# A change to a kernel

A Trainium2 kernel in Tile. Each change is traced through the code before it is run; then its result is given, and at the end why.

## The reference

~~~python
import numpy as np
def setup_inputs():
    batch, seq, hidden, n_experts, expert_hidden = 16, 512, 512, 8, 2048
    return {
        "x": np.random.randn(batch, seq, hidden).astype(np.float32),
        "router_logits": np.random.randn(batch, seq, n_experts).astype(np.float32),
        "expert_weights": np.random.randn(n_experts, hidden, expert_hidden).astype(np.float32),
    }
def reference(x: np.ndarray, router_logits: np.ndarray,
              expert_weights: np.ndarray) -> np.ndarray:
    logits_max = np.max(router_logits, axis=-1, keepdims=True)
    probs = np.exp(router_logits - logits_max)
    probs = probs / np.sum(probs, axis=-1, keepdims=True)
    batch, seq, hidden = x.shape
    n_experts = expert_weights.shape[0]
    expert_hidden = expert_weights.shape[2]
    output = np.zeros((batch, seq, expert_hidden), dtype=np.float32)
    for e in range(n_experts):
        expert_out = np.matmul(x, expert_weights[e])
        output += probs[:, :, e:e+1] * expert_out
    return output.astype(np.float32)
import numpy as _np_drawn
_drawn = setup_inputs
def setup_inputs():
    _np_drawn.random.seed(117245765)
    return _drawn()
~~~

## The kernel

This version passes the check below.

~~~python
from collections import deque
from contextlib import ExitStack, contextmanager
import concourse.bass as bass
import concourse.tile as tile
from concourse import bass_utils, mybir
from concourse.bass import ds, ts
from concourse._compat import with_exitstack
@with_exitstack
def kernel_body(
    ctx: ExitStack,
    tc: tile.TileContext,
    x: bass.AP,
    router_logits: bass.AP,
    expert_weights: bass.AP,
    out: bass.AP,
):
    nc = tc.nc
    P = 128
    f16 = mybir.dt.float16
    f32 = mybir.dt.float32
    ADD, SUB, MUL = mybir.AluOpType.add, mybir.AluOpType.subtract, mybir.AluOpType.mult
    AX = mybir.AxisListType.X
    B, S, H = x.shape
    E, _, EH = expert_weights.shape
    T = B * S
    C = H // P
    HE = E // 2
    NB = 512
    NH = EH // 2
    WARM = 10
    HQ = 256
    NHQ = T // HQ
    NI = NHQ // 2
    assert E == 8 and C == 4 and NH == 2 * NB
    x_f = x.flatten_outer_dims()
    out_f = out.flatten_outer_dims()
    dram = ctx.enter_context(tc.tile_pool(name="dram", bufs=1, space=bass.MemoryType.DRAM))
    wpool = ctx.enter_context(tc.tile_pool(name="wpool", bufs=15))
    zpool = ctx.enter_context(tc.tile_pool(name="zpool", bufs=8))
    spool = ctx.enter_context(tc.tile_pool(name="spool", bufs=3))
    xpool = ctx.enter_context(tc.tile_pool(name="xpool", bufs=10))
    hpool = ctx.enter_context(tc.tile_pool(name="hpool", bufs=12))
    cpool = ctx.enter_context(tc.tile_pool(name="cpool", bufs=1))
    K8 = 2 * C
    BLOCKS = ((0, 0), (1, 0), (0, 1), (1, 1))
    def h_tile(shape, dtype):
        return hpool.tile(shape, dtype, name="h", tag="h")
    def half():
        return h_tile([P, NB], f32)
    tiny = cpool.tile([P, 1], f32, name="tiny")
    nc.vector.memset(tiny, 0.0)
    nc.scalar.activation(out=tiny, in_=tiny, func=mybir.ActivationFunctionType.Exp)
    with tc.tile_pool(name="psum0", bufs=1, space=bass.MemoryType.PSUM) as psum0:
        zero = h_tile([P, NB], f16)
        nc.vector.memset(zero, 0.0)
        every = psum0.tile([P, 8, NB], f32, name="every")
        for i in range(WARM):
            nc.tensor.matmul(every[:, i % 8, :], zero[:, 0:P], zero, start=True, stop=True)
    psum = ctx.enter_context(tc.tile_pool(name="psum", bufs=6, space=bass.MemoryType.PSUM))
    last = {}
    ordered = [False]
    def note(i):
        last[i.ins.engine] = i.ins
        if ordered[0]:
            tc.keep_in_program_order(i)
    def dve(i):
        last[i.ins.engine] = i.ins
        tc.keep_in_program_order(i)
    act = dve
    def tt(o, a, b, op):
        dve(nc.vector.tensor_tensor(out=o, in0=a, in1=b, op=op))
    @contextmanager
    def behind():
        with ExitStack() as stack:
            for i in list(last.values()):
                stack.enter_context(tc.issue_after(i))
            yield
    def sp(o, i):
        note(nc.sync.dma_start(out=o, in_=i))
    def pool(o, i, **how):
        note(nc.gpsimd.dma_start(out=o, in_=i, **how))
    def bank():
        return psum.tile([P, NB], f32, name="ps", tag="ps")
    def bank2():
        return psum.tile([P, NB], f32, name="pt", tag="pt", bufs=2)
    def mm(ps, z, w, start, stop):
        note(nc.tensor.matmul(ps, z, w, start=start, stop=stop, skip_group_check=True))
    stored = {}
    def new_w():
        return wpool.tile([P, K8, NB], f16, name="w", tag="w")
    def new_u():
        return zpool.tile([P, K8, HQ], f16, name="u", tag="u", bufs=1)
    def new_z():
        return zpool.tile([P, K8, HQ], f16, name="z", tag="z")
    def cast_w(q, kn, e, t, parts=1):
        k, n = kn
        for c in range(0, C, C // parts):
            pool(t[:, ds(c, C // parts), :],
                 expert_weights[(q // 10 - 1) * HE + 2 * k + e, ds(c * P, C * P // parts),
                                ds((q % 10 - 1) * NH + n * NB, NB)].rearrange("(c p) n -> p c n", p=P))
    def cast_block(q, kn, t=None, parts=1):
        t = new_w() if t is None else t
        for e in range(2):
            cast_w(q, kn, e, t[:, ds(e * C, C), :], parts if e == 0 else 1)
        return t
    def kept_w(what, kn):
        if (what, kn) not in stored:
            stored[what, kn] = dram.tile([P, K8, NB], f16, name="wd")
        return stored[what, kn]
    def fetch_w(what, kn):
        t = new_w()
        note(nc.scalar.dma_start(out=t, in_=stored[what, kn]))
        return t
    def inner_sums(b, t7=None):
        w = {1: b[0, 0], 2: b[1, 0], 3: b[1, 1], 7: t7 or b[0, 1]}
        def step(p, x, y):
            if p not in w:
                w[p] = new_w()
            tt(w[p], x, y, SUB)
        return w, {5: lambda: step(5, b[0, 1], b[0, 0]), 6: lambda: step(6, b[1, 1], w[5]),
                   4: lambda: step(4, b[1, 0], w[6]), 7: lambda: step(7, b[1, 1], b[0, 1])}
    def third_sums(w):
        t = new_w().rearrange("p (s c) (h n) -> p s c h n", s=2, h=2)
        t = {5: t[:, 0, :, 0], 6: t[:, 0, :, 1], 7: t[:, 1, :, 0], 4: t[:, 1, :, 1]}
        b = w.rearrange("p (k c) (h n) -> p k c h n", k=2, h=2)
        tt(t[5], b[:, 0, :, 1], b[:, 0, :, 0], SUB)
        tt(t[6], b[:, 1, :, 1], t[5], SUB)
        tt(t[7], b[:, 1, :, 1], b[:, 0, :, 1], SUB)
        tt(t[4], b[:, 1, :, 0], t[6], SUB)
        return {**t, 1: b[:, 0, :, 0], 2: b[:, 1, :, 0], 3: b[:, 1, :, 1]}
    def softmax(lg, J, pf):
        mx = h_tile([P, J], f32)
        dve(nc.vector.tensor_reduce(out=mx, in_=lg, axis=AX, op=mybir.AluOpType.max))
        tt(lg, lg, mx.unsqueeze(2).to_broadcast([P, J, E]), SUB)
        nc.scalar.activation(out=lg, in_=lg, func=mybir.ActivationFunctionType.Exp)
        sm = h_tile([P, J], f32)
        dve(nc.vector.tensor_reduce(out=sm, in_=lg, axis=AX, op=ADD))
        dve(nc.vector.reciprocal(out=sm, in_=sm))
        n = pf.shape[1]
        tt(pf, lg.rearrange("p j e -> p e j")[:, 0:n], sm.unsqueeze(1).to_broadcast([P, n, J]), MUL)
        return pf
    lg_f = router_logits.flatten_outer_dims()
    P1, P2, PQ = 0, HE, 2 * HE
    xs0 = new_w()
    ROWS = ("(p j) h -> p j h", "(j p) h -> p j h")
    def cast_x(j):
        pool(xs0[:, ds(j, 2), :], x_f[ds(j * HQ, HQ), :].rearrange(ROWS[j // 4], p=P))
    def load_lg0(t):
        rows = lg_f.rearrange("(q h) e -> q h e", h=2 * HQ)[ds(2 * t, 2), 0:HQ]
        tile_ = lg0[t].rearrange("p (q j) e -> p q j e", j=2)
        if t == 0:
            sp(tile_, rows.rearrange("q (p j) e -> p q j e", p=P))
        else:
            for q in range(2):
                sp(tile_[:, q], rows[q].rearrange("(j p) e -> p j e", p=P))
    lg0 = [cpool.tile([P, 4, E], f32, name=f"lg0_{t}") for t in range(2)]
    load_lg0(0)
    cast_x(0)
    cast_x(2)
    ident = cpool.tile([P, P], f16, name="ident")
    nc.vector.memset(ident, 1.0)
    nc.gpsimd.affine_select(out=ident, in_=ident, compare_op=mybir.AluOpType.is_equal, fill=0.0, base=0,
                            pattern=[[-1, P]], channel_multiplier=1)
    b11 = {kn: new_w() for kn in BLOCKS}
    with behind():
        for kn in BLOCKS[:3]:
            cast_block(11, kn, b11[kn], 2 if kn == (0, 0) else 1)
    cast_x(4)
    cast_x(6)
    cast_block(11, BLOCKS[3], b11[BLOCKS[3]])
    def early_p(t):
        if t == 0:
            return softmax(lg0[t], 4, cpool.tile([P, HE, 4], f16, name="ph0"))
        pf = softmax(lg0[t], 4, cpool.tile([P, HE, 4], f32, name="pf0"))
        odd = pf.rearrange("p e (q j) -> p e q j", j=2)[:, :, :, 1]
        tt(odd[:, 0:2], odd[:, 0:2], odd[:, 2:4], ADD)
        ph = cpool.tile([P, HE, 4], f16, name="ph1")
        dve(nc.vector.tensor_copy(ph, pf))
        return ph
    def diag(p):
        d = h_tile([P, 4, P], f16)
        tt(d, ident.unsqueeze(1).to_broadcast([P, 4, P]), p.to_broadcast([P, 4, P]), MUL)
        return d
    def evacuate(o, ps, i):
        if i % 2:
            act(nc.scalar.copy(o, ps))
        else:
            dve(nc.vector.tensor_copy(o, ps))
    z0 = [zpool.tile([P, HE, C, P], f16, name="z", tag="z") for j in range(4)]
    ph0 = [early_p(0)]
    def diag_e(e):
        return diag(ph0[0][:, e].unsqueeze(2))
    def early_z0(e, d):
        for j in range(4):
            ps = bank()
            for c in range(C):
                mm(ps[:, ds(c * P, P)], xs0[:, j, ds(c * P, P)], d[:, j], c == 0, c == C - 1)
            evacuate(z0[j][:, e], ps.rearrange("p (c t) -> p c t", c=C), j)
    ones = cpool.tile([P, P], f16, name="ones")
    nc.vector.memset(ones, 1.0)
    xp1 = [[xpool.tile([P, C, HQ], f16, name=name, tag="x") for name in ("xT", "pT")] for t in range(2)]
    def diag_j(j):
        return diag(ph0[1][:, :, ds(j % 4, 1)])
    def early_xp1(j, d):
        t, rows = j // 2 - 2, ds(j % 2 * P, P)
        ps = (bank, bank2)[j % 2]()
        for c in range(C):
            mm(ps[:, ds(c * P, P)], xs0[:, j, ds(c * P, P)], ident, c == 0, c == C - 1)
        evacuate(xp1[t][0][:, :, rows], ps.rearrange("p (c t) -> p c t", c=C), 0)
        ps = (bank, bank2)[j % 2]()
        mm(ps, ones, d.rearrange("p e t -> p (e t)"), True, True)
        evacuate(xp1[t][1][:, :, rows], ps.rearrange("p (e t) -> p e t", e=HE), 1)
    R = 4
    J = HQ // R
    p_dram = dram.tile([NHQ, 3 * HE, HQ], f16, name="p_dram")
    lg_v = lg_f.rearrange("(h r j) e -> r h j e", r=R, j=J)
    lg_all = h_tile([P, J, E], f32)
    def load_logits():
        dve(nc.vector.memset(lg_all[:, 0, 0:1], 0.0))
        dve(nc.vector.memset(lg0[1][:, 0, 0:1], 0.0))
        load_lg0(1)
        for r in range(R):
            sp(lg_all[ds(r * NHQ, NHQ)], lg_v[r])
    def softmax_of_all():
        pf = softmax(lg_all, J, h_tile([P, E, J], f32))
        pq = h_tile([P, HE, J], f32)
        tt(pq, pf[:, 0:HE], pf[:, HE:E], ADD)
        low = ds(P // 2, P // 2)
        pv = pf.rearrange("p (s e) j -> p s e j", s=2)[low]
        tt(pv[:, :, 0:2], pv[:, :, 0:2], pv[:, :, 2:4], ADD)
        tt(pq[low, 0:2], pq[low, 0:2], pq[low, 2:4], ADD)
        ph = h_tile([P, 3 * HE, J], f16)
        act(nc.scalar.copy(ph[:, 0:E], pf))
        act(nc.scalar.copy(ph[:, E:], pq))
        for r in range(R):
            sp(p_dram[:, :, ds(r * J, J)], ph[ds(r * NHQ, NHQ)])
    kept = [dram.tile([2, HQ, NB], f32, name=f"kept_{i}") for i in range(NI)]
    ds_ = [diag_e(0), diag_e(1)]
    early_z0(0, ds_[0])
    ds_.append(diag_e(2))
    load_logits()
    early_z0(1, ds_[1])
    for n in range(2):
        ps = [bank2() if n == 0 and j < 2 else bank() for j in range(4)]
        for e in range(HE):
            if n == 0 and e < 2:
                early_z0(e + 2, ds_[e + 2])
                if e == 0:
                    ds_.append(diag_e(3))
            if n == 0 and e == 2:
                ph0.append(early_p(1))
                ds_ = [diag_j(j) for j in range(4, 8)]
                softmax_of_all()
                w, sums = inner_sums(b11, new_w())
                third = {1: third_sums(w[1])}
            for c in range(C):
                for j in range(4):
                    mm(ps[j], z0[j][:, e, c], b11[e // 2, n][:, e % 2 * C + c, :],
                       e + c == 0, e == HE - 1 and c == C - 1)
            if n == 1:
                for j in ((4, 5), (6, 7), (), ())[e]:
                    early_xp1(j, ds_[j - 4])
                if e == 0:
                    sums[5]()
                elif e == 1:
                    third[5] = third_sums(w[5])
        for j in range(4):
            o = half()
            act(nc.scalar.copy(o, ps[j]))
            sp(kept[j // 2][n].rearrange("(p j) m -> j p m", j=2)[j % 2], o)
    ordered[0] = True
    SLOT = 1.73
    STEPS = (1, 5, 6, 2, 7, 3, 4)
    HP = HQ // 2
    LAG = 0.3
    queue = deque()
    clock = {"pe": 0.0, "dve": 0.0}
    class Task:
        def __init__(self, cost, make):
            self.cost, self.make, self.done = cost, make, False
        def run(self):
            self.done = True
            clock["dve"] += self.cost
            self.make()
    def flush(task):
        while task is not None and not task.done:
            queue.popleft().run()
    def need(task):
        if task is not None and not task.done:
            flush(task)
            clock["pe"] = max(clock["pe"], clock["dve"])
    def later(cost, make, first=False):
        t = Task(cost, make)
        (queue.appendleft if first else queue.append)(t)
        return t
    def slack(slot=SLOT, lag=LAG):
        clock["dve"] = max(clock["dve"], clock["pe"])
        clock["pe"] += slot
        while queue and clock["dve"] < clock["pe"] - lag:
            queue.popleft().run()
    def evacuated(cost=0.69):
        clock["dve"] = max(clock["dve"], clock["pe"]) + cost
    x_dram = {}
    class XBlock:
        by_hook = False
        def __init__(self, h, tile_=None):
            self.h, self.t, self.xs, self.new = h, tile_, None, tile_ is not None
        def begin(self):
            if self.t is None and self.h in x_dram:
                self.t = xpool.tile([P, C, HQ], f16, name="xT", tag="x")
                sp(self.t, x_dram[self.h])
            elif self.t is None:
                self.xs = xpool.tile([P, HQ // P, H], f16, name="xs", tag="x")
                pool(self.xs, x_f[ds(self.h * HQ, HQ), :].rearrange("(j p) h -> p j h", p=P))
        def finish(self):
            if self.xs is not None:
                self.t = xpool.tile([P, C, HQ], f16, name="xT", tag="x")
                for j in range(HQ // P):
                    note(nc.sync.dma_start_transpose(out=self.t[:, :, ds(j * P, P)], in_=self.xs[:, j, :]))
                self.xs, self.new = None, True
        def store(self):
            if self.new:
                x_dram[self.h] = dram.tile([P, C, HQ], f16, name=f"x_{self.h}")
                sp(x_dram[self.h], self.t)
                self.new = False
    class PBlock:
        by_hook = False
        def __init__(self, h, first, tile_=None):
            self.h, self.first, self.t = h, first, tile_
        def begin(self):
            if self.t is None:
                self.t = xpool.tile([P, HE, HQ], f16, name="pT", tag="x")
                sp(self.t, p_dram[self.h, ds(self.first, HE), :].partition_broadcast(P))
        def finish(self):
            pass
        store = finish
    def times(z, k, xb, pb):
        tt(z.rearrange("p (e c) t -> p e c t", e=2), xb.t.unsqueeze(1).to_broadcast([P, 2, C, HQ]),
           pb.t[:, ds(2 * k, 2)].unsqueeze(2).to_broadcast([P, 2, C, HQ]), MUL)
    class Left:
        def __init__(self, xb, pb, less=None, of=None, kept=None):
            self.xb, self.pb, self.less, self.of, self.kept = xb, pb, less, of, kept
            self.t, self.task, self.s2, self.i = [None, None], {}, None, None
        def make(self, k):
            if self.of is not None:
                need(self.of.task[k])
            t = self.t[k] = new_z()
            times(t, k, self.xb, self.pb)
            if self.less is not None:
                u = new_u()
                times(u, k, *self.less)
                tt(t, t, u, SUB)
            if self.of is not None:
                tt(t, self.of.t[k], t, SUB)
            if self.kept is not None:
                tt(t, t, self.kept.t[:, ds(k * K8, K8), :], SUB)
        def queue_make(self, k):
            cost = 1.22 + (2.45 if self.less is not None else 0) + (0 if self.of is None and self.kept is None else 1.23)
            self.task[k] = later(cost, lambda: self.make(k))
        def queue_s2(self):
            def make():
                self.s2 = spool.tile([P, K8, HP], f16, name="d", tag="d")
                tt(self.s2, self.t[0][:, :, ds(HP, HP)], self.t[0][:, :, ds(0, HP)], SUB)
            self.task["s2"] = later(0.69, make)
        def queue_i(self):
            def make():
                self.i = new_z()
                two = "p k (h t) -> p h k t"
                tt(self.i.rearrange(two, h=2), self.t[1].rearrange(two, h=2),
                   self.s2.unsqueeze(1).to_broadcast([P, 2, K8, HP]), SUB)
            self.task["i"] = later(1.22, make)
        def op(self, p):
            need(self.task[{1: 0, 5: 0, 6: "s2", 2: 1, 4: 1, 3: "i", 7: "i"}[p]])
            if p == 6:
                return self.s2
            t, i = {1: (self.t[0], 0), 5: (self.t[0], 1), 2: (self.t[1], 0), 4: (self.t[1], 1),
                    3: (self.i, 0), 7: (self.i, 1)}[p]
            return t[:, :, ds(i * HP, HP)]
    z_dram = {}
    class ZBlock:
        by_hook = False
        def __init__(self, q):
            self.q, self.t = q, None
        def begin(self):
            self.t = new_w().rearrange("p k (two t) -> p (k two) t", two=2)
            sp(self.t, z_dram[self.q])
        def finish(self):
            pass
        store = finish
    class Thirds:
        def __init__(self, a, b, weights, room=None):
            self.a, self.b, self.weights, self.room = a, b, weights, room
            self.s, self.task = {}, None
        def make(self, p):
            e0, e1 = ds(0, C), ds(C, C)
            a, b = self.a.t[0], self.b.t[0]
            if self.room is not None and p == 5:
                t = self.room().rearrange("p (s c) (two t) -> p s c two t", s=2, two=2)
                self.places = {p: t[:, i // 2, :, i % 2] for i, p in enumerate((5, 6, 3, 7))}
            x, y, op = {5: (b[:, e0], b[:, e1], ADD), 6: (5, a[:, e0], SUB),
                        3: (a[:, e1], 6, SUB), 7: (a[:, e0], b[:, e0], SUB)}[p]
            o = h_tile([P, C, HQ], f16) if self.room is None else self.places[p]
            tt(o, *(self.s[v] if isinstance(v, int) else v for v in (x, y)), op)
            self.s[p] = o
        def queue(self):
            self.a.queue_make(0)
            self.b.queue_make(0)
            for p in (5, 6, 3, 7):
                self.task = later(0.69, lambda p=p: self.make(p))
            for left in (self.a, self.b):
                left.queue_s2()
            for left in (self.a, self.b):
                left.queue_make(1)
        def op(self, p, part):
            need(self.task)
            a, b = self.a.t[0], self.b.t[0]
            z = {1: a[:, 0:C], 2: a[:, C:K8], 4: b[:, C:K8]}.get(p)
            return (self.s[p] if z is None else z)[:, :, ds(part * HP, HP)]
    class Right:
        def __init__(self, w=None, tasks=None):
            self.w, self.task = w, tasks or {}
        def build(self, b):
            self.w, sums = inner_sums(b)
            return sums
        def queue_sum(self, sums, p, first=False):
            def make():
                flush(self.task.get({6: 5, 7: 5, 4: 6}.get(p)))
                sums[p]()
            self.task[p] = later(2.29, make, first)
        def op(self, p):
            need(self.task.get(p))
            return self.w[p]
    class Twos:
        def __init__(self, a, b, weights):
            self.a, self.b, self.weights, self.s, self.task = a, b, weights, {}, None
        def make(self):
            e0, e1 = ds(0, C), ds(C, C)
            a, b = (left.t[1][:, :, ds(0, HP)] for left in (self.a, self.b))
            t = new_z().rearrange("p (s c) (two t) -> p s c two t", s=2, two=2)
            for i, (p, x, y, op) in enumerate(((5, b[:, e0], b[:, e1], ADD), (6, 5, a[:, e0], SUB),
                                               (3, a[:, e1], 6, SUB), (7, a[:, e0], b[:, e0], SUB))):
                self.s[p] = t[:, i // 2, :, i % 2]
                tt(self.s[p], *(self.s[v] if isinstance(v, int) else v for v in (x, y)), op)
        def queue(self):
            self.task = later(1.68, self.make)
        def op(self, r):
            need(self.task)
            if r in self.s:
                return self.s[r]
            left = self.b if r == 4 else self.a
            return left.op(2)[:, ds(0 if r == 1 else C, C), :]
    TN = {2: (0, 0), 3: (0, 1), 4: (1, 0), 7: (1, 1)}
    class Product:
        def __init__(self, right, left, sink, base=None, steps=STEPS):
            self.right, self.left, self.sink, self.base, self.steps = right, left, sink, base, steps
            self.loads, self.banks, self.o = [], {}, {}
            self.apart = self.two = False
        def step(self, p):
            b = "q" if p in (5, 3) else "b" if p == 2 else "x"
            if p in (1, 5):
                self.banks[b] = (bank if p == 1 else bank2)()
            z, w = self.left.op(p), self.right.op(p)
            for k in range(K8):
                mm(self.banks[b], z[:, k, :], w[:, k, :], p in (1, 5) and k == 0, k == K8 - 1)
        def post(self, p):
            x, q, b = (self.banks.get(n) for n in "xqb")
            if self.base is not None:
                self.post_on_base(p, x, q, b)
            else:
                self.post_alone(p, x, q, b)
            if p in TN:
                self.sink(TN[p], self.o[TN[p]])
        def post_alone(self, p, x, q, b):
            o = self.o
            if p == 1 and self.two:
                o[0, 0] = half()
                act(nc.scalar.copy(o[0, 0], x))
            elif p == 1:
                self.banks["b"] = bank()
                act(nc.scalar.copy(self.banks["b"], x))
            elif p in (5, 6):
                tn = (1, 1) if p == 5 else (0, 1)
                o[tn] = half()
                act(nc.scalar.copy(o[tn], q if p == 5 else x))
            elif p in (2, 4):
                if TN[p] not in o:
                    o[TN[p]] = half()
                act(nc.scalar.copy(o[TN[p]], b if p == 2 else x))
            else:
                evacuated()
                tt(o[TN[p]], x if p == 7 else q, o[TN[p]], ADD)
        def post_on_base(self, p, x, q, b):
            o = self.o
            tn = {1: (0, 0), 5: (1, 1), 6: (0, 1)}.get(p) or TN[p]
            first = tn not in o
            base = self.base(tn) if first else o[tn]
            if first:
                o[tn] = half() if self.apart else base
            if p == 2:
                act(nc.scalar.copy(o[tn], b))
                return
            evacuated()
            if p == 1:
                self.banks["b"] = bank()
                tt(self.banks["b"], x, base, ADD)
            else:
                tt(o[tn], q if p in (5, 3) else x, base, ADD)
    KEPT_Z = 14
    ND = 7
    ON_BASE = 14
    def out_rows(q, odd, cols, tn):
        t, n = tn
        return out_f[ds((2 * q + odd) * HQ + t * HP, HP), ds(cols * NH + n * NB, NB)]
    def to_out(q, odd, cols, **how):
        return lambda tn, o: pool(out_rows(q, odd, cols, tn), o, **how)
    class Base:
        def __init__(self, source):
            self.source, self.t = source, {}
        def fetch(self, tn):
            self.t[tn] = half()
            sp(self.t[tn], self.source(tn))
        def __call__(self, tn):
            return self.t[tn]
    INNER = ((0, 0), (1, 1), (0, 1), (1, 0))
    stages = []
    hooks, late, wait_for = {}, {}, {}
    def at(stage, slot, make):
        hooks.setdefault((stage, slot), []).append(make)
    def add(*products):
        stages.append(products)
        return len(stages) - 1
    right = {r: Right() for r in (2, 5, 6, 7, 4, 3)}
    right[1] = Right(w, {p: Task(2.29, sums[p]) for p in (6, 7, 4)})
    lefts, xs, ps_, bases = {}, {}, {}, {}
    def xblock(h):
        if h not in xs:
            xs[h] = XBlock(h)
        return xs[h]
    def left_of(r, q, fresh=True):
        a, b = 2 * q, 2 * q + 1
        if r == 1:
            pt = PBlock(a, P1, xp1[q - 2][1] if q in (2, 3) else None)
            if q in (2, 3):
                xs[a] = XBlock(a, xp1[q - 2][0])
            return Left(xblock(a), pt), [xblock(a), pt]
        if r in (2, 4):
            h, pt = (a, PBlock(a, P2)) if r == 2 else (b, PBlock(b, P2))
            return Left(xblock(h), pt), [xblock(h), pt]
        if r == 5:
            pt = PBlock(b, PQ)
            return Left(xblock(b), pt), [xblock(b), pt]
        if r == 6:
            pt = PBlock(a, P1)
            return Left(xblock(a), pt, of=lefts[5, q]), [xblock(a), pt]
        if r == 3 and q < KEPT_Z:
            pt, kept_z = PBlock(a, P2), ZBlock(q)
            return Left(xblock(a), pt, kept=kept_z), [xblock(a), pt, kept_z]
        pa, pb = PBlock(a, P1 if r == 7 else PQ), PBlock(b, P1 if r == 7 else PQ)
        return Left(xblock(a), pa, (xblock(b), pb)), [xblock(a), pa, xblock(b), pb]
    def kept_rows(q):
        return lambda tn: kept[q][tn[1], ds(tn[0] * HP, HP), :]
    def product(r, q, **how):
        left, loads = left_of(r, q)
        lefts[r, q] = left
        p = None
        if r == 1:
            def sink(tn, o):
                pool(kept_rows(q)(tn), o)
            p = Product(right[1], left, sink)
        elif r == 2:
            if q >= ON_BASE:
                bases[2, q] = Base(kept_rows(q))
            p = Product(right[2], left, to_out(q, 0, 0), bases.get((2, q)))
        elif r == 5:
            bases[6, q] = m1 = Base(kept_rows(q))
            m1.task = {}
            p = Product(right[5], left, to_out(q, 1, 0))
        elif r == 6:
            m1 = bases[6, q]
            def base(tn):
                need(m1.task[tn])
                return m1.t[tn]
            p = Product(right[6], left, to_out(q, 0, 1), base)
        elif r == 7:
            base = bases[7, q] = Base(lambda tn: out_rows(q, 0, 1, tn))
            p = Product(right[7], left, to_out(q, 1, 1), base)
        elif r == 4:
            p = Product(right[4], left, to_out(q, 1, 0, accum_op=ADD), products[7, q].o.__getitem__)
        else:
            p = Product(right[3], left, to_out(q, 0, 1, accum_op=ADD), **how)
        p.loads = loads
        products[r, q] = p
        return p
    products = {}
    def start_loads(stage):
        if stage < len(stages):
            for p in stages[stage]:
                for load in p.loads:
                    if not load.by_hook:
                        load.begin()
    def finish_loads(stage):
        if stage < len(stages):
            for p in stages[stage]:
                for load in p.loads:
                    load.finish()
    def store_loads(stage):
        if stage < len(stages):
            for p in stages[stage]:
                for load in p.loads:
                    load.store()
    def queue_left(left):
        if not left.task:
            left.queue_make(0)
            left.queue_s2()
            left.queue_make(1)
    thirds = {}
    def by_thirds(stage):
        some = stages[stage]
        left = thirds[stage]
        cols = [ds(i * HQ, HQ) for i in range(2)]
        place, keep = {}, {}
        def at_once(what):
            if what not in place:
                t = place[what] = (bank2 if what[0] == "x" else bank)()
                if what[0] in "gh":
                    some["gh".index(what[0])].banks["x" if what[1] == 1 else "q"] = t
            return place[what]
        slot = 0
        for n, (p, r) in enumerate(((1, 1), (5, 1), (1, 5), (1, 6), (5, 6), (5, 5), (1, 2),
                                    (1, 7), (5, 7), (1, 3), (1, 4), (5, 2), (5, 3), (5, 4))):
            if n in (0, 4, 7, 11):
                for make in hooks.get((stage, slot), ()):
                    make()
                slot += 1
                if slot == 2:
                    queue_lefts(stage + 1)
                    start_loads(stage + 2)
            x = at_once(("x", p))[:, cols[0]]
            q = at_once("q")[:, cols[p // 5]] if n > 1 else None
            g = at_once(("g", p))
            if r == 1:
                if left.room is None and p == 1:
                    kept_ = zpool.tile([P, 2, NB], f32, name="z", tag="z")
                    keep = {1: kept_[:, 0], 5: kept_[:, 1]}
                elif left.room is not None:
                    keep[p] = half()
            o = q if r in (5, 3) else g[:, cols[0]] if r == 2 else x
            z, w = left.op(r, p // 5), left.weights[p][r]
            for c in range(C):
                mm(o, z[:, c, :], w[:, c, :], (r == 1 or (p, r) == (1, 5)) and c == 0, c == C - 1)
            slack(0.4375, LAG if n < 6 else 1.3)
            if r == 1:
                act(nc.scalar.copy(g[:, cols[0]], x))
            elif r == 5:
                act(nc.scalar.copy(keep[p][:, cols[1]], q))
            elif r == 6:
                act(nc.scalar.copy(keep[p][:, cols[0]], x))
            elif r == 7:
                evacuated(0.42)
                tt(at_once(("h", p))[:, cols[1]], x, keep[p][:, cols[1]], ADD)
            elif r == 3:
                evacuated(0.42)
                tt(g[:, cols[1]], q, keep[p][:, cols[0]], ADD)
                if p == 1:
                    some[0].post(1)
            elif r == 4:
                act(nc.scalar.copy(place["h", p][:, cols[0]], x))
                if p == 1:
                    some[1].post(1)
        for product in some:
            product.post(5)
        return 4
    twos = {}
    def by_twos(stage):
        some, of = stages[stage], twos[stage]
        c0, c1 = (ds(i * HQ, HQ) for i in range(2))
        x, q, g, h = bank2(), bank2(), bank(), bank()
        keep = []
        def small(r):
            o = q if r in (5, 3) else g if r == 2 else x
            o = o[:, c1 if o is q else c0]
            z, w = of.op(r), of.weights[2][r]
            for c in range(C):
                mm(o, z[:, c, :], w[:, c, :], r in (1, 5) and c == 0, c == C - 1)
            slack(0.4375, 1.3)
            if r == 1:
                act(nc.scalar.copy(g[:, c0], x[:, c0]))
            elif r == 5:
                keep.append(half())
                act(nc.scalar.copy(keep[0][:, c1], q[:, c1]))
            elif r == 6:
                act(nc.scalar.copy(keep[0][:, c0], x[:, c0]))
            elif r == 7:
                evacuated(0.42)
                tt(h[:, c1], x[:, c0], keep[0][:, c1], ADD)
            elif r == 3:
                evacuated(0.42)
                tt(g[:, c1], q[:, c1], keep[0][:, c0], ADD)
                end(0, g)
            elif r == 4:
                act(nc.scalar.copy(h[:, c0], x[:, c0]))
                end(1, h)
        def end(i, of):
            o = some[i].o[0, 0]
            evacuated()
            tt(o, of, o, ADD)
            some[i].sink((0, 0), o)
        def full(i, p):
            some[i].step(p)
            slack()
            some[i].post(p)
        for slot, todo in enumerate((((1,), (5,)), ((0, 6),), ((6,), (2,)), ((1, 6), (7,), (3,)), ((0, 7),), ((4,), (1, 7))), 4):
            for make in hooks.get((stage, slot), ()):
                make()
            for what in todo:
                (small if len(what) == 1 else full)(*what)
            if slot + 1 == 5:
                store_loads(stage + 1)
            if slot + 1 == 7:
                finish_loads(stage + 2)
        return 10
    def queue_lefts(stage):
        if stage in thirds:
            if thirds[stage].task is None:
                thirds[stage].queue()
        elif stage < len(stages):
            for p in stages[stage]:
                queue_left(p.left)
    def run(stage):
        some = stages[stage]
        if stage in twos:
            twos[stage].queue()
        for p in some:
            p.left.queue_i()
        n = by_thirds(stage) if stage in thirds else 0
        if stage in twos:
            n = by_twos(stage)
        for i in range(n // 2, len(some[0].steps)):
            for p in some:
                for make in hooks.get((stage, n), ()):
                    make()
                p.step(p.steps[i])
                slack()
                p.post(p.steps[i])
                n += 1
                if n == wait_for.get(stage, 1):
                    queue_lefts(stage + 1)
                if n == late.get(stage, 1):
                    start_loads(stage + 2)
                if n == 5:
                    store_loads(stage + 1)
                if n == 7:
                    finish_loads(stage + 2)
    def fetch_at(stage, slot, base, *tns):
        for tn in tns:
            at(stage, slot, lambda tn=tn: base.fetch(tn))
    for q in range(2, 16, 2):
        add(product(1, q), product(1, q + 1))
    xs.clear()
    for q in (2, 4, 0, 6, 8, 10, 12, 14):
        add(product(2, q), product(2, q + 1))
    for q in range(ON_BASE, 16):
        k = len(stages) - 1
        for slot, tn in zip((8, 10, 12, 13), INNER):
            fetch_at(k if tn == (1, 0) else k - 1, 3 if tn == (1, 0) else slot, bases[2, q], tn)
    xs.clear()
    k5 = add(product(5, 0), product(5, 1))
    add(product(6, 0))
    for q in range(1, 15):
        add(product(6, q), product(5, q + 1))
    some = product(6, 15)
    xs.clear()
    k7 = add(some, product(7, 0))
    for q in range(15):
        add(product(4, q), product(7, q + 1))
    some = product(4, 15)
    xs.clear()
    k3 = add(some, product(3, KEPT_Z))
    for q in range(0, KEPT_Z, 2):
        add(product(3, q), product(3, q + 1))
    end = add(product(3, 15))
    late[k3 - 1] = 6
    late[k3] = 10
    late[k7] = 12
    products[4, 15].apart = True
    def claim(of, tn):
        of[tn] = half()
    at(k7 - 1, 7, lambda: claim(products[5, 15].o, (1, 0)))
    def joined(q, tn):
        m1 = bases[6, q]
        m1.task[tn] = later(0.69, lambda: tt(m1.t[tn], m1.t[tn], products[5, q].o[tn], SUB), True)
    for q in range(16):
        k = k5 + 1 + q
        duo = len(stages[k - 1]) == 2
        for slot, tn in zip((2, 4, 6, 8) if duo else (1, 2, 3, 4), INNER):
            fetch_at(k - 1, slot, bases[6, q], tn)
        for tn, where in zip(INNER, ((k - 1, 12), (k - 1, 13), (k - 1, 13), (k, 3)) if duo
                             else ((k - 1, 5), (k - 1, 6), (k - 1, 6), (k, 3))):
            at(*where, lambda q=q, tn=tn: joined(q, tn))
        for slot, tn in zip((7, 9, 11, 17) if q else (10, 12, 14, 17), INNER):
            fetch_at(k7 + q - 1 + slot // 14, slot % 14, bases[7, q], tn)
    def wedge(kn, e):
        t = new_w()
        a, b = t[:, ds(0, C), :], t[:, ds(C, C), :]
        rows = ds(e * C, C)
        own = b11[kn][:, rows, :]
        def casts():
            cast_w(12, kn, e, a)
            cast_w(22, kn, e, b)
        def send(what, u):
            pool(kept_w(what, kn)[:, rows, :], u)
        def t3():
            u = new_u().rearrange("p (c two) t -> p c (two t)", two=2)
            tt(u, b, a, SUB)
            send("t3", u)
        def in_place():
            tt(own, own, a, SUB)
        def t2():
            send("b22", b)
            tt(a, b, own, ADD)
            send("t2", a)
        return casts, [t3, in_place, t2]
    def wedge_at(stage, slot, kn, e, then):
        made = []
        def begin():
            casts, made_ = wedge(kn, e)
            casts()
            made.extend(made_)
        def go_on():
            for make in made:
                later(1.22, make)
        at(stage, slot, begin)
        at(*then, go_on)
    b21, t2 = {}, {}
    def cast21(kn):
        b21[kn] = cast_block(21, kn)
    for kn, where in zip(((0, 0), (0, 1), (1, 1), (1, 0)), ((1, 8), (3, 2), (5, 0), (5, 9))):
        at(*where, lambda kn=kn: cast21(kn))
    def sums_at(stage, slot, r, of, ps, first=False):
        def go():
            if right[r].w is None:
                right[r].sums = right[r].build(of)
            for p in ps:
                right[r].queue_sum(right[r].sums, p, first)
        at(stage, slot, go)
    sums_at(ND - 1, 5, 2, b21, (5,))
    sums_at(ND - 1, 7, 2, b21, (6,))
    sums_at(ND - 1, 9, 2, b21, (7,))
    sums_at(ND - 1, 12, 2, b21, (4,))
    ODD = 0, 1
    for i, (kn, e) in enumerate((kn, e) for kn in (ODD, (0, 0), (1, 1), (1, 0)) for e in range(2)):
        stage = ND + i - 2 if kn != ODD else 2 + 2 * i
        wedge_at(stage, 2, kn, e, (stage + 1, 0))
    def fetch_at_w(stage, slot, of, what, kn):
        at(stage, slot, lambda: of.__setitem__(kn, fetch_w(what, kn)))
    ORDER = ((0, 0), (0, 1), (1, 1), (1, 0))
    made = {}
    def cast_odd(q):
        made[q] = cast_block(q, ODD)
    def odd_t4():
        def make():
            tt(made[21], made[21], t2[ODD], SUB)
            pool(kept_w("t4", ODD), made.pop(21))
        later(2.29, make)
    def sums_in_place(part, b, r, cost):
        def one(p, o, x, y):
            def make():
                tt(o, x, y, SUB)
                part(p, o)
            return later(cost, make)
        one(5, b[0, 0], b[0, 1], b[0, 0])
        one(7, b[0, 1], b[1, 1], b[0, 1])
        one(6, b[1, 1], b[1, 1], b[0, 0])
        return one(4, b[1, 0], b[1, 0], b[1, 1])
    last2 = k5 - 1
    at(last2, 8, lambda: cast_odd(21))
    for i, kn in enumerate(ORDER):
        fetch_at_w(last2, 2 + 2 * i, t2, "t2", kn)
    for stage, slot, p in ((last2 - 2, 8, 5), (last2 - 1, 6, 6), (last2 - 1, 10, 7), (last2, 1, 4)):
        sums_at(stage, slot, 5, b11, (p,))
    sums_at(last2, 9, 6, t2, (5, 6))
    at(k5, 4, odd_t4)
    sums_at(k5, 5, 6, t2, (7, 4))
    at(k5, 9, lambda: queue_left(stages[k5 + 2][0].left))
    def slots_after(stage, slot, n):
        slot += n
        while slot >= 7 * len(stages[stage]):
            slot -= 7 * len(stages[stage])
            stage += 1
        return stage, slot
    def part_of(what, kn, chunks):
        return kept_w(what, kn)[:, chunks, :]
    last_part = [None]
    def by_parts(stage, slot, every, r, load, between, when):
        for j in range(4):
            b, chunks = {}, ds(2 * j, 2)
            def begin(b=b, j=j, chunks=chunks):
                flush(last_part[0])
                t = new_w()
                for i, kn in enumerate(ORDER):
                    b[kn] = t[:, ds(2 * i, 2), :]
                    load(b[kn], kn, j, chunks)
            def go_on(b=b, chunks=chunks):
                for kn in b:
                    if kn != ODD:
                        between(b[kn], kn, chunks)
            def end(b=b, chunks=chunks):
                last_part[0] = sums_in_place(lambda p, o: pool(part_of((r, p), (0, 0), chunks), o), b, r, 0.69)
            at(*slots_after(stage, slot, j * every), begin)
            if between is not None:
                at(*slots_after(stage, slot, j * every + when[0]), go_on)
            at(*slots_after(stage, slot, j * every + when[-1]), end)
    def cast_part(q):
        def load(t, kn, j, chunks):
            k, n = kn
            pool(t, expert_weights[(q // 10 - 1) * HE + 2 * k + j // 2, ds(j % 2 * 2 * P, 2 * P),
                                   ds((q % 10 - 1) * NH + n * NB, NB)].rearrange("(c p) n -> p c n", p=P))
        return load
    def load_part(what):
        def load(t, kn, j, chunks):
            pool(t, part_of(what, kn, chunks))
        return load
    def load_p4(t, kn, j, chunks):
        (load_part("t4") if kn == ODD else cast_part(21))(t, kn, j, chunks)
    def less_t2(t, kn, chunks):
        def make():
            tt(t, t, t2[kn][:, chunks, :], SUB)
            pool(part_of("t4", kn, chunks), t)
        later(0.69, make)
    by_parts(k5 + 2, 4, 38, 4, load_p4, less_t2, (9, 20))
    by_parts(k7 + 4, 4, 36, 3, load_part("b22"), None, (9,))
    RAW = {1: (0, 0), 2: (1, 0), 3: (1, 1)}
    def turnover(stage, place, r, raw, every=3):
        right[r].w = {}
        def fetch(p):
            if p in RAW:
                right[r].w[p] = fetch_w(raw, RAW[p])
            else:
                right[r].w[p] = fetch_w((r, p), (0, 0))
        if every == 3:
            at(stage - 1, 9, lambda: fetch(1))
        for i, p in enumerate(STEPS[every == 3:]):
            at(*slots_after(stage, place + 1, every * i), lambda p=p: fetch(p))
    t3, ahead = {}, {}
    def begin_ahead():
        ahead[5] = fetch_w("t3", ODD)
    def ahead_part(e):
        ahead[e] = new_u().rearrange("p (c two) t -> p c (two t)", two=2)
        note(nc.scalar.dma_start(out=ahead[e], in_=part_of("t3", (0, 0), ds(e * C, C))))
    def ahead_sum(e):
        o = ahead[5][:, ds(e * C, C), :]
        right[7].task[5] = later(1.22, lambda: tt(o, o, ahead[e], SUB))
    at(k7 - 3, 1, begin_ahead)
    for e, load, go in ((0, (k7 - 3, 2), (k7 - 3, 9)), (1, (k7 - 3, 13), (k7 - 2, 6))):
        at(*load, lambda e=e: ahead_part(e))
        at(*go, lambda e=e: ahead_sum(e))
    for slot, kn in zip((2, 4, 6, 8), ((0, 0), (1, 1), (1, 0), ODD)):
        fetch_at_w(k7 - 1, slot, t3, "t3", kn)
    def build_7():
        right[7].sums = right[7].build(t3)
        right[7].w[5] = ahead[5]
    at(k7 - 1, 9, build_7)
    for stage, slot, p in ((k7 - 1, 11, 6), (k7, 2, 7), (k7, 3, 4)):
        sums_at(stage, slot, 7, t3, (p,), p == 6)
    turnover(k7, 0, 4, "t4")
    turnover(k3 - 1, 1, 3, "b22", 2)
    for q in range(KEPT_Z):
        z_dram[q] = dram.tile([P, 2 * K8, HQ], f16, name=f"z_{q}")
        def keep_z(k, q=q):
            sp(z_dram[q][:, ds(k * K8, K8), :], lefts[6, q].t[k])
        k, half_way = k5 + 1 + q, 7 * len(stages[k5 + q]) * 9 // 14
        at(k - 1, half_way, lambda keep_z=keep_z: keep_z(0))
        at(k, 5, lambda keep_z=keep_z: keep_z(1))
    def load_z(q):
        load = products[3, q].loads[-1]
        load.by_hook = True
        return load.begin
    at(k3 - 1, 10, load_z(0))
    at(k3, 2, load_z(1))
    third2, third3 = {}, {}
    def third_at(stage, slot, of, r, p):
        def make():
            of[p] = third_sums(right[r].w[p])
        at(stage, slot, lambda: later(2.76, make))
    third_at(1, 5, third, 1, 2)
    for stage in range(2, ND - 1):
        twos[stage] = Twos(*(p.left for p in stages[stage]), third)
        for p in stages[stage]:
            p.two = True
    third_at(ND, 5, third2, 2, 1)
    third_at(ND, 7, third2, 2, 5)
    third_at(k3, 3, third3, 3, 1)
    third_at(k3, 5, third3, 3, 5)
    wait_for[k3] = 6
    wait_for[k7] = 4
    def add_kept(q, n, t):
        pool(out_f[ds(2 * q * HQ + t * HP, HP), ds(n * NB, NB)], kept[q][n, ds(t * HP, HP), :], accum_op=ADD)
    for first, stage, every in ((0, k7 + 3, 15), (12, k3 + 5, 14)):
        for n, q in enumerate(range(first, min(first + 12, ON_BASE))):
            for i in range(4):
                at(*slots_after(stage, 0, every * n + every * i // 4), lambda q=q, i=i: add_kept(q, i // 2, i % 2))
    finish = products[3, 15]
    finish.base = Base(lambda tn: out_rows(15, 0, 1, tn))
    finish.sink = lambda tn, o: sp(out_rows(15, 0, 1, tn), o)
    for slot, tn in zip((6, 8, 10, 12), INNER):
        fetch_at(end - 1, slot, finish.base, tn)
    finish.steps = (1, 5, 6, 3, 7, "2a", 4, "2b")
    cols = {"2a": ds(0, NB // 2), "2b": ds(NB // 2, NB // 2)}
    ends = {}
    def step_at_end(p, step=finish.step):
        if p not in cols:
            return step(p)
        z, w, c = finish.left.op(2), finish.right.op(2), cols[p]
        for k in range(K8):
            mm(ends[p][:, c], z[:, k, :], w[:, k, c], False, k == K8 - 1)
    def post_at_end(p, post=finish.post):
        o = finish.base((0, 0))
        if p == 1:
            for half_, c in cols.items():
                ends[half_] = bank()
                tt(ends[half_][:, c], finish.banks["x"][:, c], o[:, c], ADD)
        elif p in cols:
            c = cols[p]
            rows = out_rows(15, 0, 1, (0, 0))[:, c]
            if p == "2a":
                dve(nc.vector.tensor_copy(o[:, c], ends[p][:, c]))
                sp(rows, o[:, c])
            else:
                act(nc.scalar.copy(o[:, c], ends[p][:, c]))
                note(nc.scalar.dma_start(out=rows, in_=o[:, c]))
        else:
            post(p)
    finish.step, finish.post = step_at_end, post_at_end
    for stage in range(1, ND):
        thirds[stage] = Thirds(*(p.left for p in stages[stage]), third)
    for stage in range(ND + 1, last2):
        thirds[stage] = Thirds(*(p.left for p in stages[stage]), third2)
    for stage in range(k3 + 1, end):
        thirds[stage] = Thirds(*(p.left for p in stages[stage]), third3, new_w)
    need_first = [right[1].task[p] for p in (6, 7, 4)]
    for p in (2, 3):
        lefts[1, p].queue_make(0)
    queue.append(need_first[0])
    for p in (2, 3):
        lefts[1, p].queue_s2()
    for p in (2, 3):
        lefts[1, p].queue_make(1)
    queue.extend(need_first[1:])
    start_loads(1)
    store_loads(0)
    finish_loads(1)
    for k in range(len(stages)):
        run(k)
_INS = ['x', 'router_logits', 'expert_weights']
_OUTS = [((16, 512, 2048), 'float32')]
def kernel(**inputs):
    import numpy as _np
    import concourse.bacc as _bacc
    import concourse.tile as _tile
    from concourse import mybir as _mybir
    from concourse.bass_utils import run_bass_kernel_spmd as _run
    nc = _bacc.Bacc("TRN2", target_bir_lowering=False, num_devices=1)
    arrays, args = {}, []
    for name in _INS:
        a = _np.ascontiguousarray(inputs[name])
        if a.dtype.kind in "iu":
            a = a.astype(_np.int64)
        arrays[f"in_{name}_dram"] = a
        args.append(nc.dram_tensor(f"in_{name}_dram", a.shape, _mybir.dt.from_np(a.dtype), kind="ExternalInput").ap())
    for i, (shape, dtype) in enumerate(_OUTS):
        dt = _mybir.dt.from_np(_np.dtype(dtype))
        args.append(nc.dram_tensor(f"out_{i}_dram", shape, dt, kind="ExternalOutput").ap())
    with _tile.TileContext(nc) as tc:
        kernel_body(tc, *args)
    r = _run(nc, [arrays], core_ids=[0])
    got = tuple(r.results[0][f"out_{i}_dram"] for i in range(len(_OUTS)))
    return got[0]
~~~

## The check

Each version is built for the chip and then run in the instruction-level simulator with its race detector on. The run must end, and the outputs must be finite and agree with the reference within bounds. A version can fail by a data race, a semaphore race, a deadlock, NaN or inf, wrong values, a read of memory that it has not written, or a refusal by the build. The simulator fills memory that was never written with NaN and refuses most reads of bytes that still belong to an earlier tile. Tile gives a tile its slot at its first write; tiles of one tag take their slots in the order in which the code first writes them, while other ready work may be reordered; a deadlock over slots is found when the kernel is built.

## Change 1, to the kernel above

~~~diff
--- before.py
+++ after.py
@@ -388,8 +388,8 @@
             pass
         store = finish
     class Thirds:
-        def __init__(self, a, b, weights, room=None):
-            self.a, self.b, self.weights, self.room = a, b, weights, room
+        def __init__(self, a, b, weights, room=None, apart=True):
+            self.a, self.b, self.weights, self.room, self.apart = a, b, weights, room, apart
             self.s, self.task = {}, None
         def make(self, p):
             e0, e1 = ds(0, C), ds(C, C)
@@ -508,6 +508,7 @@
     KEPT_Z = 14
     ND = 7
     ON_BASE = 14
+    WITH_KEPT = (5, 1, 7, 9, 11)
     def out_rows(q, odd, cols, tn):
         t, n = tn
         return out_f[ds((2 * q + odd) * HQ + t * HP, HP), ds(cols * NH + n * NB, NB)]
@@ -568,7 +569,7 @@
                 pool(kept_rows(q)(tn), o)
             p = Product(right[1], left, sink)
         elif r == 2:
-            if q >= ON_BASE:
+            if q >= ON_BASE or q in WITH_KEPT:
                 bases[2, q] = Base(kept_rows(q))
             p = Product(right[2], left, to_out(q, 0, 0), bases.get((2, q)))
         elif r == 5:
@@ -639,10 +640,10 @@
             q = at_once("q")[:, cols[p // 5]] if n > 1 else None
             g = at_once(("g", p))
             if r == 1:
-                if left.room is None and p == 1:
+                if left.apart and p == 1:
                     kept_ = zpool.tile([P, 2, NB], f32, name="z", tag="z")
                     keep = {1: kept_[:, 0], 5: kept_[:, 1]}
-                elif left.room is not None:
+                elif not left.apart:
                     keep[p] = half()
             o = q if r in (5, 3) else g[:, cols[0]] if r == 2 else x
             z, w = left.op(r, p // 5), left.weights[p][r]
@@ -663,9 +664,11 @@
                 tt(g[:, cols[1]], q, keep[p][:, cols[0]], ADD)
                 if p == 1:
                     some[0].post(1)
+                elif some[1].base is not None:
+                    some[1].post(1)
             elif r == 4:
                 act(nc.scalar.copy(place["h", p][:, cols[0]], x))
-                if p == 1:
+                if p == 1 and some[1].base is None:
                     some[1].post(1)
         for product in some:
             product.post(5)
@@ -709,7 +712,7 @@
             some[i].step(p)
             slack()
             some[i].post(p)
-        for slot, todo in enumerate((((1,), (5,)), ((0, 6),), ((6,), (2,)), ((1, 6), (7,), (3,)), ((0, 7),), ((4,), (1, 7))), 4):
+        for slot, todo in enumerate((((1,), (0, 6)), ((5,), (6,)), ((1, 6),), ((2,), (7,), (3,)), ((0, 7),), ((4,), (1, 7))), 4):
             for make in hooks.get((stage, slot), ()):
                 make()
             for what in todo:
@@ -759,10 +762,11 @@
     xs.clear()
     for q in (2, 4, 0, 6, 8, 10, 12, 14):
         add(product(2, q), product(2, q + 1))
-    for q in range(ON_BASE, 16):
-        k = len(stages) - 1
-        for slot, tn in zip((8, 10, 12, 13), INNER):
-            fetch_at(k if tn == (1, 0) else k - 1, 3 if tn == (1, 0) else slot, bases[2, q], tn)
+    for q in (*WITH_KEPT, *range(ON_BASE, 16)):
+        k = next(i for i, some in enumerate(stages) if products.get((2, q)) in some)
+        for slot, tn in zip((8, 10, 12) if q >= ON_BASE else (10, 12, 13), INNER):
+            fetch_at(k - 1, slot, bases[2, q], tn)
+        fetch_at(k, 3, bases[2, q], INNER[3])
     xs.clear()
     k5 = add(product(5, 0), product(5, 1))
     add(product(6, 0))
@@ -995,10 +999,9 @@
     wait_for[k7] = 4
     def add_kept(q, n, t):
         pool(out_f[ds(2 * q * HQ + t * HP, HP), ds(n * NB, NB)], kept[q][n, ds(t * HP, HP), :], accum_op=ADD)
-    for first, stage, every in ((0, k7 + 3, 15), (12, k3 + 5, 14)):
-        for n, q in enumerate(range(first, min(first + 12, ON_BASE))):
-            for i in range(4):
-                at(*slots_after(stage, 0, every * n + every * i // 4), lambda q=q, i=i: add_kept(q, i // 2, i % 2))
+    for n, q in enumerate(q for q in range(ON_BASE) if q not in WITH_KEPT):
+        for i in range(4):
+            at(*slots_after(k7 + 3, 0, 20 * n + 5 * i), lambda q=q, i=i: add_kept(q, i // 2, i % 2))
     finish = products[3, 15]
     finish.base = Base(lambda tn: out_rows(15, 0, 1, tn))
     finish.sink = lambda tn, o: sp(out_rows(15, 0, 1, tn), o)
@@ -1036,7 +1039,7 @@
     for stage in range(ND + 1, last2):
         thirds[stage] = Thirds(*(p.left for p in stages[stage]), third2)
     for stage in range(k3 + 1, end):
-        thirds[stage] = Thirds(*(p.left for p in stages[stage]), third3, new_w)
+        thirds[stage] = Thirds(*(p.left for p in stages[stage]), third3, new_w, False)
     need_first = [right[1].task[p] for p in (6, 7, 4)]
     for p in (2, 3):
         lefts[1, p].queue_make(0)
~~~

### Trace

1. The hunks, in order.
 - `Thirds.__init__` gains `apart=True`.
 - `WITH_KEPT = (5, 1, 7, 9, 11)` is new.
 - `product(2, q)` gets a `Base(kept_rows(q))` for those q as well. This brings in tag "h" tiles and SP loads from `kept`.
 - `by_thirds` chooses the `keep` storage by `left.apart`.
 - `some[1].post(1)` moves from (1,4) to (5,3) when `some[1]` has a base. This touches tag "ps" and DVE.
 - `by_twos` reorders its small and full steps.
 - The fetch hooks for `bases[2, q]` cover seven q.
 - `add_kept` skips WITH_KEPT and is respaced.
 - The third3 `Thirds` pass `new_w, False`.

2. `apart`. For third and third2 the old test was `room is None`, and now `apart` is True: the same z tile. For third3, `room` was new_w, and now `apart` is False: `half()` for p=1 and p=5. At p=5 with `apart` True neither branch runs and `keep[5]` already exists. Behaviour is identical.

3. Which stages get a base? Stages 0 to 6 hold r=1. Stages 7 to 14 hold r=2 for pairs (2,3), (4,5), (0,1), (6,7), (8,9), (10,11), (12,13), (14,15). WITH_KEPT falls in stages 8, 9, 10, 11 and 12. Every one is odd, hence `some[1]`, and all are `Thirds` stages (8..13). `some[0]` there has no base, so `some[0].post(1)` at (1,3) remains `post_alone`. Stage 14 takes the plain path as before.

4. Does the value stay right? `kept_rows(q)(t,n)` reads `kept[q][n, t*128.., :]`; `add_kept` added the same bytes to `out` rows 2q*256+t*128, columns n*512. The sink `to_out(q,0,0)` writes exactly those rows and columns. For q=1 the early code stores j=2,3 through "(p j)", matching `cast_x(2)` on rows 512..767, so `kept[1]` is in natural row order. Now the base is added once and `add_kept` skips those q: no double count and no omission.

5. New `add_kept` schedule: nine q (0,2,3,4,6,8,10,12,13), offset 20n+5i, last 160+15=175. From stage k7+3 with 14 slots each, 175 = 12*14+7, that is stage k7+15, slot 7. k3 is k7+16, so this is an ordinary pair stage and the hook fires. First is k7+3 slot 0, after all r=2 outputs. Each hook is registered before `run`.

6. Banks in a based stage. Tag "ps" has 6 slots. First writes: g1, g5, q, h1, h5, then b0 at (1,3): six live. b1 is the seventh and needs q's slot. The suspicion is that b1 is now written by DVE, whereas q's last reader is also DVE, so a write placed at (1,4) would block its own release. The code puts `some[1].post(1)` directly after `tt(g[:, cols[1]], q, keep[p][:, cols[0]], ADD)` at p=5, so q's last reader precedes b1's writer in DVE order. No cycle.

7. Is h1 complete by then? `h[:, cols[1]]` is written at (1,7), cols[0] by ACT at (1,4), index 10; (5,3) is index 12. Yes. Step 6, which accumulates into h1, comes afterwards, so `x` still holds product 1 alone. The tt has one PSUM input (h1) and one SBUF input (base), with an fp32 output to PSUM: legal on VectorE.

8. Written bits. Step 2 accumulates with start False onto b1. The Trainium skill (PSUM page) says a DVE write leaves the bits alone, a start clears a whole bank, and the seed survives only where bits are set. b1 may inherit q's slot. q starts at (1,5) on cols[0], clearing all 512; (5,5) without start overwrites cols[1] and sets them. Both precede (5,3), so all bits are set. The half-bank starts on x and on the q of `by_twos` are in tag "pt", where the next user begins with a start. The b1 accumulation is sound.

9. Remaining posts with a base: post(5) adds h5 into base (1,1); post(6) uses base (0,1); post(2) copies b into o[0,0], the base tile; 7 and 3 add to o; 4 takes base (1,0). Every tile is fetched first: (0,0), (1,1), (0,1) at stage k-1 slots 10, 12, 13; (1,0) at stage k slot 3, which `by_thirds` runs at n=11. For q=14,15 the slots are 8,10,12 and 3, as before. `kept` for q=5..11 is written in stages 1..4, and for q=1 in the prologue.

10. Tag "h", 12 slots of 2048 B. At the fullest point of stage 8: four sums for stage 9, four base tiles, `some[0]` o[1,1] and o[0,1], and o[0,0] at post 2, which leaves at once: 11. At slot 13: sums 4, next bases 3, base (1,0) and one output being drained: 9. Tail outputs wait only on DMAs whose inputs are computed earlier. In stage 7 before slot 10: sums 4, outputs (0,1) twice, first base: 7. No slot cycle appears.

11. SP order ahead of the fetches. Stage 9 has x for q=0,1 without a DRAM copy: stage 8's four tiles, two xs, two pT, two xT make 10, the xpool limit. Stage 8's tiles are released by DVE makes queued in stage 7, independent of the base loads. The SP queue advances.

12. `by_twos`. The small order stays 1,5,6,2,7,3,4; full(0,6) and full(1,6) still precede both 7s. Small(1) starts x, while full(0,6) accumulates in g1, another bank. Small(5) starts q before small(3). "ps" live: g1,g5,h1,h5,g,h = 6. "h" peak: sums 4, outputs 6, keep 1 = 11, unchanged. Could a DVE write waiting for a z slot held by the Twos sums block? Their last PE reader, small(3), needs PE and ACT steps but no DVE evacuation from small(7), because small(7) writes h and small(3) accumulates in q. It closes.

13. Weighing: no step found a fault. The riskiest new access is the DVE seed of b1 in a seventh "ps" tile, closed by its place after the (5,3) tt, q's last reader, and by (5,5) setting the remaining bits. What is left is slot timing under the reordered DVE queue. A pass is forecast.

Verdict before the run: it passes the check (chance of passing: 85 in 100).

### Result

The version passed the check. It also gave the right result on a Trainium2 chip.

## Why change 1 passed

A near version deadlocked:

~~~text
DeadlockException: Deadlock detected!
Tile ps_2550 (needed by I-2551, InstTensorTensor from kernel.py::71) is waiting for a slot of tag 'ps' (without tag= or offset=, a tile's tag is its name) of pool 'psum' (bufs=6); all of that tag's slots are held by ps_2472, ps_2482, ps_2488, ps_2530, ps_2536, ps_2543.
If the tiles on a line above must be live at the same time, raise bufs= for their tag or give some of them another tag.
  line 1073, in kernel: with _tile.TileContext(nc) as tc:
~~~

From that version to this one:

~~~diff
--- before.py
+++ after.py
@@ -389,6 +389,6 @@
         store = finish
     class Thirds:
-        def __init__(self, a, b, weights, room=None):
-            self.a, self.b, self.weights, self.room = a, b, weights, room
+        def __init__(self, a, b, weights, room=None, apart=True):
+            self.a, self.b, self.weights, self.room, self.apart = a, b, weights, room, apart
             self.s, self.task = {}, None
         def make(self, p):
@@ -641,8 +641,8 @@
             g = at_once(("g", p))
             if r == 1:
-                if left.room is None and p == 1:
+                if left.apart and p == 1:
                     kept_ = zpool.tile([P, 2, NB], f32, name="z", tag="z")
                     keep = {1: kept_[:, 0], 5: kept_[:, 1]}
-                elif left.room is not None:
+                elif not left.apart:
                     keep[p] = half()
             o = q if r in (5, 3) else g[:, cols[0]] if r == 2 else x
@@ -665,7 +665,9 @@
                 if p == 1:
                     some[0].post(1)
+                elif some[1].base is not None:
+                    some[1].post(1)
             elif r == 4:
                 act(nc.scalar.copy(place["h", p][:, cols[0]], x))
-                if p == 1:
+                if p == 1 and some[1].base is None:
                     some[1].post(1)
         for product in some:
@@ -763,6 +765,7 @@
     for q in (*WITH_KEPT, *range(ON_BASE, 16)):
         k = next(i for i, some in enumerate(stages) if products.get((2, q)) in some)
-        for slot, tn in zip((8, 10, 12, 13), INNER):
-            fetch_at(k if tn == (1, 0) else k - 1, 3 if tn == (1, 0) else slot, bases[2, q], tn)
+        for slot, tn in zip((8, 10, 12) if q >= ON_BASE else (10, 12, 13), INNER):
+            fetch_at(k - 1, slot, bases[2, q], tn)
+        fetch_at(k, 3, bases[2, q], INNER[3])
     xs.clear()
     k5 = add(product(5, 0), product(5, 1))
@@ -1037,5 +1040,5 @@
         thirds[stage] = Thirds(*(p.left for p in stages[stage]), third2)
     for stage in range(k3 + 1, end):
-        thirds[stage] = Thirds(*(p.left for p in stages[stage]), third3, new_w)
+        thirds[stage] = Thirds(*(p.left for p in stages[stage]), third3, new_w, False)
     need_first = [right[1].task[p] for p in (6, 7, 4)]
     for p in (2, 3):
~~~

The place that could most easily have broken is the seventh tile of tag "ps" in a `by_thirds` stage whose second product has a base. With bufs=6, g1, g5, q, h1, h5 and the first product's "b" bank fill the tag by (1,3). The second "b" bank must take q's slot.

With a base its first write is on VectorE: `tt(self.banks["b"], x, base, ADD)`. The last reader of q is also on VectorE, `tt(g[:, cols[1]], q, keep[p][:, cols[0]], ADD)` at (5,3), and `tt` holds program order.

The near version called `some[1].post(1)` at (1,4), two entries before (5,3). Its message fits: an InstTensorTensor needs ps_2550 while six "ps" tiles hold every slot. The message does not map ids to tiles, so q is likely ps_2488.

The passing version adds `elif some[1].base is not None:` after the (5,3) `tt` and skips the (1,4) call. The unbased product may stay at (1,4): its first write is `act(nc.scalar.copy(self.banks["b"], x))`. ACT can wait while VectorE goes on to release q.

The rule is from the message and the stated slot model: a slot-taking write must not precede, on an ordered engine, the access that frees the slot.

The trace in hindsight. The forecast was right. Step 6 decided it: it counted six live "ps" tiles, named b1 as the seventh, and said that a write "placed at (1,4) would block its own release", which is what the near version's message shows. Steps 7 and 8 rightly added that h1 is complete at index 12 and that q's matmuls leave all written bits set for the seed.

The pass bears out, for this build, that no slot cycle arises from the "h" tiles of step 10, the SP order of step 11 or the z slots of step 12; it does not confirm the exact counts. The right result on the chip supports the seed of step 8 for that run.

To carry over. When the first write of a PSUM tile moves from ScalarE to an ordered VectorE queue and its tag is full, check that the last reader of the slot it must inherit does not stand later on that same queue.
